# A change to a kernel

A Trainium2 kernel in Tile. Each change is traced through the code before it is run; then its result is given, and at the end why.

## The inputs

From the reference program:

~~~python
D_MODEL = 1024
BATCH = 1
SEQ = 256
DEPTH = 1
DEC_BATCH = 1
DEC_SEQ = 256
PAST_LEN = 128
GRID_W = 64
N_MEM = 256
MLSTM_HEADS = 4
MLSTM_DH = D_MODEL // 8
MLSTM_W = MLSTM_HEADS * MLSTM_DH
MLSTM_CHUNK = 128
ATTN_DH = 128
ATTN_HEADS = D_MODEL // ATTN_DH
KV_HEADS = 2
ATTN_GROUP = ATTN_HEADS // KV_HEADS
ATTN_W = ATTN_HEADS * ATTN_DH
Q_BLOCK = 128
ROPE_AXIS_DIM = ATTN_DH // 2
ROPE_THETA = 10000.0
MEM_HEADS = 4
MEM_DH = 128
MEM_W = MEM_HEADS * MEM_DH
N_BRANCH = 3
D_FF = ((8 * D_MODEL // 3 + 127) // 128) * 128
CONV_W = 3
DEEPNORM_ALPHA = (2.0 * DEPTH) ** 0.25
DEEPNORM_BETA = (8.0 * DEPTH) ** -0.25
LN_EPS = 1e-5
IN_SPLITS = (MLSTM_W, MLSTM_W, MLSTM_W, MLSTM_W, 4 * MLSTM_HEADS,
             ATTN_W, KV_HEADS * ATTN_DH, KV_HEADS * ATTN_DH, MEM_W, N_BRANCH * D_MODEL)
IN_W = sum(IN_SPLITS)
kernel_name = "hybrid_mlstm_gqa_mem_encoder"
~~~

The reference program's inputs, by name, type and shape:

~~~text
x_prompt: float32 [1, 256, 1024]
x_sample: float32 [1, 256, 1024]
mem_prompt: float32 [1, 256, 1024]
mem_sample: float32 [1, 256, 1024]
ln_in_g: float32 [1024]
ln_in_b: float32 [1024]
w_in: float32 [1, 1024, 7184]
mlstm_gate_bias: float32 [1, 16]
mlstm_conv_w: float32 [1, 3, 1024]
mlstm_conv_b: float32 [1, 1024]
mlstm_norm_g: float32 [1, 512]
attn_q_norm_g: float32 [1, 128]
attn_k_norm_g: float32 [1, 128]
w_mem_kv: float32 [1, 1024, 1024]
w_branch_mlstm: float32 [1, 512, 1024]
w_branch_attn: float32 [1, 1024, 1024]
w_branch_mem: float32 [1, 512, 1024]
w_out: float32 [1, 1024, 1024]
ln1_g: float32 [1, 1024]
ln1_b: float32 [1, 1024]
w_ffn_up: float32 [1, 1024, 5632]
ffn_conv_w: float32 [1, 3, 5632]
ffn_conv_b: float32 [1, 5632]
w_ffn_down: float32 [1, 2816, 1024]
ln2_g: float32 [1, 1024]
ln2_b: float32 [1, 1024]
~~~

## The kernel

This version passes the check below.

~~~python
import math
from collections import deque
from contextlib import ExitStack
import numpy as np
import concourse.bass as bass
import concourse.tile as tile
from concourse import mybir
from concourse.masks import make_identity
from concourse._compat import with_exitstack
F32 = mybir.dt.float32
F32R = mybir.dt.float32r
AF = mybir.ActivationFunctionType
ALU = mybir.AluOpType
AX = mybir.AxisListType
P = 128
D = 1024
KT = D // P
T = 256
NT = 512
NTT = NT // P
HM = 4
HA = 8
HC = 4
DH = 128
DFF = 2816
NF = DFF // P
EPS = 1e-5
ALPHA = 2.0 ** 0.25
SCALE = DH ** -0.5
NEG = -1.0e30
MAX_EXP = 88.7
C_QK, C_V, C_QA, C_KV, C_QC, C_G = 0, 1024, 2064, 3088, 3600, 4112
LOOKAHEAD = 3
NW = 6
NA = 62
EARLY = 2
WARM = 2
class Encoder:
    def __init__(self, ctx, tc, io):
        self.tc, self.nc, self.io = tc, tc.nc, io
        pool = lambda name, bufs, **kw: ctx.enter_context(tc.tile_pool(name=name, bufs=bufs, **kw))
        self.cst = pool("cst", 1)
        self.wraw = pool("wraw", 3)
        self.whl = pool("whl", NW)
        self.acts = pool("acts", NA)
        self.vpool = pool("vpool", 1)
        self.small = pool("small", 2)
        self.pd = pool("pd", 4, space=bass.MemoryType.PSUM)
        self.pa = pool("pa", 4, space=bass.MemoryType.PSUM)
        self.dram = pool("dram", 1, space=bass.MemoryType.DRAM)
        self.jobs = []
        self.side = deque()
    def a(self, name, dtype=F32):
        return self.acts.tile([P, 512], dtype, tag="a", name=name)
    def ps(self, name, dense=False):
        if dense:
            return self.pd.tile([P, 512], F32, tag="pd", name=name)
        return self.pa.tile([P, 512], F32, tag="pa", name=name)
    def sm(self, shape, tag, bufs=2):
        return self.small.tile(shape, F32, tag=tag, name=tag, bufs=bufs)
    def split(self, src, name, scale=None):
        nc = self.nc
        hi, lo = self.a(f"{name}h", F32R), self.a(f"{name}l", F32R)
        n = src.free_size()
        h, l = hi[:, :n], lo[:, :n]
        if scale is None:
            nc.scalar.copy(h, src)
            nc.vector.tensor_tensor(l, src, h.bitcast(F32), op=ALU.subtract)
        else:
            nc.scalar.activation(h, src, AF.Copy, scale=scale)
            nc.vector.scalar_tensor_tensor(
                l, src, scale, h.bitcast(F32), op0=ALU.mult, op1=ALU.subtract
            )
        return hi, lo
    def load_chunk(self, w, k0, nk, c0, ncol):
        nc = self.nc
        n = nk * ncol
        raw = self.wraw.tile([P, 1024], F32, tag="raw", name="raw")
        nc.sync.dma_start(
            raw[:, :n].rearrange("p (k c) -> p k c", k=nk),
            w[k0 * P : (k0 + nk) * P, c0 : c0 + ncol].rearrange("(k p) c -> p k c", p=P),
        )
        return raw
    def split_chunk(self, raw, nk, ncol, pieces):
        nc = self.nc
        n = nk * ncol
        hi = self.whl.tile([P, 1024], F32R, tag="hi", name="whi")
        lo = self.whl.tile([P, 1024], F32R, tag="lo", name="wlo")
        for i in range(pieces):
            s = slice(i * n // pieces, (i + 1) * n // pieces)
            nc.scalar.copy(hi[:, s], raw[:, s])
            nc.vector.tensor_tensor(lo[:, s], raw[:, s], hi[:, s].bitcast(F32), op=ALU.subtract)
        return [t[:, :n].rearrange("p (k c) -> p k c", k=nk) for t in (hi, lo)]
    def rsqrt(self, out, in_):
        self.nc.gpsimd.tensor_tensor(
            out, in_, self.mhalf.to_broadcast(list(in_.shape)), op=ALU.pow
        )
    def tr(self, out, in_):
        self.nc.tensor.transpose(out.bitcast(F32R), in_, self.identr)
    def mm3(self, ps, lh, ll, rh, rl, first, last):
        mm = self.nc.tensor.matmul
        mm(ps, lh, rh, start=first, stop=False)
        mm(ps, lh, rl, start=False, stop=False)
        mm(ps, ll, rh, start=False, stop=last)
    def stat(self, chunk, sub, x, evac, name, k0=0):
        def run():
            wh, wl = chunk()
            ps = self.ps(name, dense=True)
            nk = wh.shape[1]
            c = slice(sub * P, sub * P + P)
            for k in range(nk):
                xh, xl = x[k0 + k]
                self.mm3(ps, wh[:, k, c], wl[:, k, c], xh, xl, k == 0, k == nk - 1)
            evac(ps)
        return run
    def chunk(self, *args):
        return Chunk(self, args)
    def add_stat(self, w, c0, ntile, x, evac, name):
        nk = len(x)
        per = max(1, 1024 // (nk * P))
        for i in range(ntile):
            if i % per == 0:
                ch = self.chunk(w, 0, nk, c0 + i * P, per * P)
            self.jobs.append(([ch], self.stat(ch.get, i % per, x, lambda p, i=i: evac(i, p), f"{name}{i}")))
    def add_nat(self, w, c0, ncol, x, evac, name):
        nk = len(x)
        box = {}
        for c in range(nk // 2):
            ch = self.chunk(w, 2 * c, 2, c0, ncol)
            def run(c=c, ch=ch):
                wh, wl = ch.get()
                for t in range(NTT):
                    if c == 0:
                        box[t] = self.ps(f"{name}{t}", dense=True)
                    ts = slice(t * P, t * P + P)
                    for kk in range(2):
                        k = 2 * c + kk
                        xh, xl = x[k]
                        mm = self.nc.tensor.matmul
                        o = box[t][:, :ncol]
                        mm(o, xh[:, ts], wh[:, kk, :], start=(k == 0), stop=False)
                        mm(o, xh[:, ts], wl[:, kk, :], start=False, stop=False)
                        mm(o, xl[:, ts], wh[:, kk, :], start=False, stop=(k == nk - 1))
                    if c == nk // 2 - 1:
                        evac(t, box[t])
            self.jobs.append(([ch], run))
    def add(self, fn):
        self.jobs.append(([], fn))
    def flush(self):
        while self.side:
            self.side.popleft()()
    def add_flush(self):
        self.jobs.append((None, self.flush))
    def run_jobs(self):
        jobs = self.jobs
        nxt = 0
        flushes = [i for i, j in enumerate(jobs) if j[0] is None] + [len(jobs)]
        last = {}
        for i, (chunks, _) in enumerate(jobs):
            for c in chunks or ():
                last[id(c)] = i
        live = lambda i: sum(1 for c in made if last[id(c)] >= i)
        made = []
        for i, (chunks, run) in enumerate(jobs):
            while nxt < len(jobs) and nxt <= i + LOOKAHEAD:
                new = [c for c in jobs[nxt][0] or () if c not in made]
                if nxt > i and live(i) + len(new) > NW:
                    break
                for c in new:
                    c.get()
                    made.append(c)
                nxt += 1
            run()
            left = next(f for f in flushes if f >= i) - i
            for _ in range(-(-len(self.side) // max(1, left))):
                if self.side:
                    self.side.popleft()()
        self.jobs = []
    def constants(self):
        nc, io, cst = self.nc, self.io, self.cst
        tmp = self.a("tmp")[:, :P]
        make_identity(nc, tmp)
        self.identr = cst.tile([P, P], F32R, name="identr")
        nc.scalar.copy(self.identr, tmp)
        self.ident = self.identr.bitcast(F32)
        self.anti = cst.tile([P, P], F32, name="anti")
        nc.gpsimd.memset(self.anti, 0.0)
        nc.gpsimd.affine_select(
            out=self.anti, in_=self.anti, compare_op=ALU.not_equal, fill=1.0,
            base=-(P - 1), pattern=[[1, P]], channel_multiplier=1,
        )
        self.mhalf = cst.tile([P, 1], F32, name="mhalf")
        nc.vector.memset(self.mhalf, -0.5)
        self.mask = []
        for sgn in (1, -1):
            m = cst.tile([P, P], F32, name=f"mask{sgn}")
            nc.gpsimd.memset(m, 0.0)
            nc.gpsimd.affine_select(
                out=m, in_=m, compare_op=ALU.is_ge, fill=NEG,
                base=0, pattern=[[sgn, P]], channel_multiplier=-sgn,
            )
            self.mask.append(m)
    def late_constants(self):
        nc, io, cst = self.nc, self.io, self.cst
        rows = self.a("rows")[:56, :].rearrange("p (j c) -> p j c", j=4)
        nc.vector.memset(rows, 0.0)
        for j in range(3):
            nc.sync.dma_start(rows[0:44, j, :], io["ffn_conv_w"][0, j].rearrange("(f p) -> f p", p=P))
            nc.sync.dma_start(rows[44:52, j, :], io["mlstm_conv_w"][0, j].rearrange("(f p) -> f p", p=P))
        nc.sync.dma_start(rows[0:44, 3, :], io["ffn_conv_b"][0].rearrange("(f p) -> f p", p=P))
        nc.sync.dma_start(rows[44:52, 3, :], io["mlstm_conv_b"][0].rearrange("(f p) -> f p", p=P))
        nc.sync.dma_start(rows[52:56, 0, :], io["mlstm_norm_g"][0].rearrange("(f p) -> f p", p=P))
        ps = self.ps("colp")
        for j in range(4):
            nc.tensor.transpose(ps[:, j * 56 : j * 56 + 56], rows[:, j, :], self.ident[:56, :56])
        self.col = cst.tile([P, 4, 56], F32, name="col")
        nc.vector.tensor_copy(self.col, ps[:, :224].rearrange("p (j f) -> p j f", j=4))
        self.ng = cst.tile([P, HM], F32, name="ng")
        nc.vector.tensor_scalar(self.ng, self.col[:, 0, 52:56], 0.25, None, op0=ALU.mult)
        self.gbias = cst.tile([P, 16], F32, name="gbias")
        nc.sync.dma_start(self.gbias, io["mlstm_gate_bias"][0].partition_broadcast(P))
        rope = self.a("rope").rearrange("p (c k d) -> p c k d", c=2, k=2)
        nc.sync.dma_start(rope, io["rope"].rearrange("(c p) k d -> p c k d", p=P))
        self.rope = {}
        for which, nm in (("q", "attn_q_norm_g"), ("k", "attn_k_norm_g")):
            g = self.a("gn")[:, :P]
            nc.sync.dma_start(g, io[nm][0].partition_broadcast(P))
            tb = cst.tile([P, 2, 2, P], F32, name=f"rope{which}")
            for c in range(2):
                nc.vector.tensor_tensor(tb[:, c, 0, :], rope[:, c, 0, :], g, op=ALU.mult)
                o = tb[:, c, 1, :].rearrange("p (x s d) -> p x s d", x=2, s=2)
                i = rope[:, c, 1, :].rearrange("p (x s d) -> p x s d", x=2, s=2)
                gg = g.rearrange("p (x s d) -> p x s d", x=2, s=2)
                for s in range(2):
                    nc.vector.tensor_tensor(o[:, :, s, :], i[:, :, s, :], gg[:, :, 1 - s, :], op=ALU.mult)
            self.rope[which] = tb
    def gains(self, g, b):
        out = []
        for v in (g, b):
            v = v[0] if len(v.shape) == 2 else v
            t = [self.a("gain") for _ in range(2)]
            for h in range(2):
                self.nc.sync.dma_start(t[h], v[h * 512 : h * 512 + 512].partition_broadcast(P))
            out.append(t)
        return out
    def norm_stats(self, y, tag="ln", bufs=2, st=None):
        nc = self.nc
        if st is None:
            st = self.sm([P, 2, 6], "lnst")
            for h in range(2):
                nc.vector.bn_stats(st[:, h, :], y[h])
        mv = self.sm([P, 4], f"{tag}mv", bufs)
        nc.vector.bn_aggr(mv[:, 0:2], st.rearrange("p a b -> p (a b)"))
        nc.vector.tensor_scalar(mv[:, 2:3], mv[:, 1:2], EPS, None, op0=ALU.add)
        self.rsqrt(mv[:, 3:4], mv[:, 2:3])
        return mv
    def layer_norm(self, y, gb, st=None, share=False):
        nc = self.nc
        mv = self.norm_stats(y, st=st)
        own = range(1 if share else 2)
        for h in own:
            nc.vector.scalar_tensor_tensor(
                y[h], y[h], mv[:, 0:1], gb[0][h], op0=ALU.subtract, op1=ALU.mult
            )
        if share:
            self.shift(mv)
            self.standardise(y, mv, (1,))
            self.gain_rows(y, gb, (1,))
        for h in own:
            nc.vector.scalar_tensor_tensor(
                y[h], y[h], mv[:, 3:4], gb[1][h], op0=ALU.mult, op1=ALU.add
            )
    def standardise(self, y, mv, halves=(0, 1)):
        for h in halves:
            self.nc.scalar.activation(y[h], y[h], AF.Identity, bias=mv[:, 2:3], scale=mv[:, 3:4])
    def shift(self, mv):
        self.nc.vector.scalar_tensor_tensor(
            mv[:, 2:3], mv[:, 0:1], -1.0, mv[:, 3:4], op0=ALU.mult, op1=ALU.mult
        )
    def gain_rows(self, y, gb, halves=(0, 1)):
        for h in halves:
            self.nc.gpsimd.tensor_tensor(y[h], y[h], gb[0][h], op=ALU.mult)
            self.nc.gpsimd.tensor_tensor(y[h], y[h], gb[1][h], op=ALU.add)
    def load_row(self, pair, t, name):
        r = [self.a(f"{name}{t}{h}") for h in range(2)]
        self.fill_row(pair, t, r)
        return r
    def fill_row(self, pair, t, r):
        for h in range(2):
            self.nc.sync.dma_start(
                r[h], pair[t // 2][0, (t % 2) * P : (t % 2) * P + P, h * 512 : h * 512 + 512]
            )
    def turn_part(self, rows, ts, out, name, fs=(0, KT), affine=None):
        nc = self.nc
        n = len(ts) * P
        per = 512 // n
        cs = slice(ts[0] * P, ts[0] * P + n)
        for f0 in range(fs[0], fs[1], per):
            ps = self.ps(f"{name}p{f0}")
            src_of = {}
            for j in range(per):
                f = f0 + j
                for i, t in enumerate(ts):
                    src = rows[t][f // 4][:, (f % 4) * P : (f % 4) * P + P]
                    nc.tensor.transpose(ps[:, j * n + i * P : j * n + i * P + P], src, self.ident)
            for j in range(per):
                if f0 + j not in out:
                    out[f0 + j] = (self.a(f"{name}{f0 + j}h", F32R), self.a(f"{name}{f0 + j}l", F32R))
                hi = out[f0 + j][0][:, cs]
                if affine is None:
                    nc.scalar.copy(hi, ps[:, j * n : j * n + n])
                else:
                    f = f0 + j
                    z = src_of[f] = self.a("affine")[:, :n]
                    nc.scalar.activation(
                        z, ps[:, j * n : j * n + n], AF.Identity,
                        bias=affine[1][:, f : f + 1], scale=affine[0][:, f : f + 1],
                    )
                    nc.vector.tensor_copy(hi, z)
            for j in range(per):
                hi, lo = [z[:, cs] for z in out[f0 + j]]
                src = src_of[f0 + j] if affine else ps[:, j * n : j * n + n]
                (nc.gpsimd if affine else nc.vector).tensor_tensor(lo, src, hi.bitcast(F32), op=ALU.subtract)
    def attend(self, heads, qparts, kparts, v, hT):
        nc = self.nc
        units = [(h, g) for h in heads for g in range(2)]
        q, prob, probT, o = {}, {}, {}, {}
        def scores(h, g):
            ps = self.ps(f"sc{h}{g}")
            kh, kl = kparts(h)
            qh, ql = q[h]
            ks = slice(g * T, g * T + T)
            for qt in range(2):
                qs = slice(g * T + qt * P, g * T + qt * P + P)
                self.mm3(ps[:, qt * T : qt * T + T], qh[:, qs], ql[:, qs], kh[:, ks], kl[:, ks], True, True)
            s3 = ps.rearrange("p (a b) -> p a b", a=2)
            nm = self.sm([P, 2], "nmax", 4)
            nc.vector.tensor_reduce(nm, s3, axis=AX.X, op=ALU.max, negate=True)
            p = self.a("prob")
            rs = self.sm([P, 2], "rsum", 4)
            for qt in range(2):
                nc.scalar.activation(
                    p[:, qt * T : qt * T + T], s3[:, qt, :], AF.Exp,
                    bias=nm[:, qt : qt + 1], accum_out=rs[:, qt : qt + 1],
                )
            nc.vector.reciprocal(rs, rs)
            for qt in range(2):
                nc.vector.tensor_scalar(
                    p[:, qt * T : qt * T + T], p[:, qt * T : qt * T + T],
                    rs[:, qt : qt + 1], None, op0=ALU.mult,
                )
            pr = self.a("probr", F32R)
            nc.sync.dma_start(pr.bitcast(F32), p)
            prob[h, g] = pr
        def turn(h, g):
            p = prob.pop((h, g))
            pt = self.ps(f"pt{h}{g}")
            for kt in range(2):
                for qt in range(2):
                    self.tr(
                        pt[:, kt * T + qt * P : kt * T + qt * P + P],
                        p[:, qt * T + kt * P : qt * T + kt * P + P],
                    )
            probT[h, g] = self.split(pt, "probT")
        def values(h, g):
            ph, pl = probT.pop((h, g))
            if g == 0:
                o[h] = self.ps(f"o{h}")
            for kt in range(2):
                ks = slice(kt * T, kt * T + T)
                vh, vl = v(h, g, kt)
                self.mm3(o[h][:, g * T : g * T + T], vh, vl, ph[:, ks], pl[:, ks], kt == 0, kt == 1)
            if g == 1:
                hT[h] = self.split(o.pop(h), f"att{h}", scale=0.5)
        steps = []
        n = len(units)
        for i in range(-1, n + 2):
            def f(i=i):
                if i + 1 < n and units[i + 1][1] == 0:
                    q[units[i + 1][0]] = qparts(units[i + 1][0])
                if i >= 2:
                    values(*units[i - 2])
                if 0 <= i - 1 < n:
                    turn(*units[i - 1])
                if 0 <= i < n:
                    scores(*units[i])
            steps.append(f)
        return steps
    def ev_conv_silu(self, out):
        def f(i, ps):
            nc = self.nc
            w = [self.col[:, j, 44 + i : 45 + i] for j in range(4)]
            y = self.a("mcv")
            self.conv(y, ps, w)
            th = self.a("mth")
            nc.scalar.activation(th, y, AF.Tanh, scale=0.5)
            o = self.a(f"mqk{i}")
            nc.vector.scalar_tensor_tensor(o, th, 1.0, y, op0=ALU.add, op1=ALU.mult)
            out[i] = o
        return f
    def conv(self, y, ps, w):
        nc = self.nc
        nc.scalar.activation(y, ps, AF.Identity, bias=w[3], scale=w[1])
        y3 = y.rearrange("p (g t) -> p g t", g=2)
        p3 = ps.rearrange("p (g t) -> p g t", g=2)
        nc.vector.scalar_tensor_tensor(
            y3[:, :, 1:T], p3[:, :, 0 : T - 1], w[0], y3[:, :, 1:T], op0=ALU.mult, op1=ALU.add
        )
        nc.vector.scalar_tensor_tensor(
            y3[:, :, 0 : T - 1], p3[:, :, 1:T], w[2], y3[:, :, 0 : T - 1], op0=ALU.mult, op1=ALU.add
        )
    def mlstm_inputs(self):
        nc = self.nc
        self.vx = []
        for t in range(NTT):
            v = self.vpool.tile([P, HM, DH + 1], F32, name=f"vx{t}")
            nc.gpsimd.memset(v[:, :, DH : DH + 1], 1.0)
            self.vx.append(v)
        self.oT = {}
        self.gates = {}
    def ev_vog(self, b):
        def f(t, ps):
            nc = self.nc
            vx = self.vx[t]
            if b == 0:
                nc.scalar.copy(vx[:, 0:3, 0:DH], ps[:, 0:384].rearrange("p (h d) -> p h d", h=3))
                return
            if b == 1:
                nc.scalar.copy(vx[:, 3, 0:DH], ps[:, 0:P])
                self.oT[t] = self.a(f"oT{t}")
                nc.scalar.activation(self.oT[t][:, 0:200], ps[:, P:328], AF.Tanh, scale=0.5)
                return
            nc.scalar.activation(self.oT[t][:, 200:512], ps[:, 0:312], AF.Tanh, scale=0.5)
            if t == 0:
                self.gt = self.a("gates")
                nc.gpsimd.memset(self.gt, 0.0)
            g = self.gt[:, t * P : t * P + P].rearrange("p (d y h) -> p d y h", d=2, y=2)
            for d in range(2):
                nc.vector.tensor_tensor(
                    g[:, d, :, 4 * d : 4 * d + 4],
                    ps[:, 312 + 8 * d : 320 + 8 * d].rearrange("p (y h) -> p y h", y=2),
                    self.gbias[:, 8 * d : 8 * d + 8].rearrange("p (y h) -> p y h", y=2),
                    op=ALU.add,
                )
            self.gates[t] = g
        return f
    def mlstm_steps(self, qk, hT):
        nc = self.nc
        steps = []
        S = {}
        def rows():
            ps = self.ps("rows")
            for g in range(2):
                for c in range(2):
                    o = ps[0:64, (2 * g + c) * P : (2 * g + c + 1) * P]
                    fwd = self.gates[2 * g + c][:, 0].rearrange("p y h -> p (y h)")
                    bwd = self.gates[2 * g + 1 - c][:, 1].rearrange("p y h -> p (y h)")
                    nc.tensor.matmul(o, fwd, self.ident, start=True, stop=False)
                    nc.tensor.matmul(o, bwd, self.anti, start=False, stop=True)
            li = ps[0:8, :]
            tile8 = lambda n: self.a(n)[0:8, :]
            keep, drop = tile8("m_keep"), tile8("m_drop")
            for z, bulk, head in ((keep, 1.0, 0.0), (drop, 0.0, NEG)):
                nc.gpsimd.memset(z, bulk)
                nc.gpsimd.memset(z.rearrange("p (a b) -> p a b", a=4)[:, :, 0:1], head)
            fp, e, lf = tile8("m_fp"), tile8("m_e"), tile8("m_lf")
            nc.scalar.copy(fp, ps[32:40, :])
            nc.scalar.activation(e, fp, AF.Abs)
            nc.scalar.activation(e, e, AF.Exp, scale=-1.0)
            nc.scalar.activation(e, e, AF.Ln, bias=1.0)
            nc.vector.scalar_tensor_tensor(lf, fp, 0.0, e, op0=ALU.min, op1=ALU.subtract)
            bl, c, cm = tile8("m_bl"), tile8("m_c"), tile8("m_cm")
            nc.vector.tensor_tensor_scan(bl, keep, lf, 0.0, op0=ALU.mult, op1=ALU.add)
            nc.vector.tensor_tensor(c, li, bl, op=ALU.subtract)
            nc.vector.tensor_tensor_scan(cm, drop, c, 0.0, op0=ALU.add, op1=ALU.max)
            v4 = lambda t: t.rearrange("p (g c i) -> p g c i", g=2, c=2)
            blv, cv, cmv = v4(bl), v4(c), v4(cm)
            cx = self.cst.tile([8, 2], F32, name="m_cx")
            mp = self.cst.tile([8, 2], F32, name="m_mp")
            nc.vector.tensor_scalar(cx, cmv[:, :, 0, P - 1], 0.0, None, op0=ALU.max)
            nc.vector.tensor_tensor(mp, blv[:, :, 0, P - 1], cx, op=ALU.add)
            M = tile8("m_M")
            Mv = v4(M)
            nc.vector.tensor_scalar(Mv[:, :, 0, :], cmv[:, :, 0, :], 0.0, None, op0=ALU.max)
            wt = tile8("m_wt")
            wv = v4(wt)
            for g in range(2):
                nc.vector.tensor_scalar(Mv[:, g, 1, :], cmv[:, g, 1, :], mp[:, g : g + 1], None, op0=ALU.max)
                nc.vector.tensor_scalar(wv[:, g, 0, :], cv[:, g, 0, :], cx[:, g : g + 1], None, op0=ALU.subtract)
                nc.vector.tensor_scalar(
                    wv[:, g, 1, :], Mv[:, g, 1, :], mp[:, g : g + 1], -1.0, op0=ALU.subtract, op1=ALU.mult
                )
            nc.scalar.activation(wt, wt, AF.Exp)
            fl, nM = tile8("m_fl"), e
            nc.vector.tensor_tensor(fl, bl, M, op=ALU.add)
            nc.vector.tensor_scalar(fl, fl, -MAX_EXP, None, op0=ALU.max)
            nc.scalar.activation(fl, fl, AF.Exp, scale=-1.0)
            nc.vector.tensor_scalar(nM, M, -1.0, None, op0=ALU.mult)
            S["rows"] = (c, wt, fl, nM)
        def columns():
            ps = self.ps("colsT")
            for i, q in enumerate(S["rows"]):
                for ch in range(4):
                    j = i * 4 + ch
                    nc.tensor.transpose(ps[:, j * 8 : j * 8 + 8], q[:, ch * P : ch * P + P], self.ident[:8, :8])
            cols = self.cst.tile([P, 4, 4, 8], F32, name="m_cols")
            nc.scalar.copy(cols.rearrange("p a b c -> p (a b c)"), ps[:, 0:128])
            S["cols"] = cols
        def flipped():
            cols = S["cols"]
            ps2 = self.ps("colsB")
            flip = self.cst.tile([P, 16, 4], F32, name="m_flip")
            nc.vector.tensor_copy(flip, cols.rearrange("p a b c -> p (a b) c")[:, :, 4:8])
            nc.tensor.matmul(ps2[:, 0:64], self.anti, flip.rearrange("p a b -> p (a b)"), start=True, stop=True)
            bcols = self.cst.tile([P, 4, 4, 4], F32, name="m_bcols")
            nc.scalar.copy(bcols.rearrange("p a b c -> p (a b c)"), ps2[:, 0:64])
            S["bcols"] = bcols
            nat = self.cst.tile([P, 4, 2, 4], F32, name="m_nat")
            for t in range(NTT):
                for d in range(2):
                    nc.gpsimd.tensor_copy(nat[:, t, d, :], colq(3, d, t))
            S["nat"] = nat
        def colq(q, d, t):
            if d == 0:
                return S["cols"][:, q, t, 0:4]
            return S["bcols"][:, q, t ^ 1, :]
        def spread():
            ps = self.ps("natT")
            nc.tensor.transpose(ps[0:32, 0:P], S["nat"].rearrange("p a b c -> p (a b c)"), self.ident)
            r = self.cst.tile([32, P], F32, name="m_natT")
            nc.scalar.copy(r, ps[0:32, 0:P])
            md = self.dram.tile([NTT, 2, 512], F32, name="md")
            nc.sync.dma_start(md.rearrange("a b (h c) -> (a b h) c", h=HM), r)
            S["md"] = md
            load(0)
        def load(t):
            for d in range(2):
                p = S["p", t, d] = self.a("pw")
                nc.sync.dma_start(p, S["md"][t, d].partition_broadcast(P))
        idle = lambda: None
        steps += [rows, *[idle] * 5, columns, *[idle] * 3, flipped, *[idle] * 3, spread, idle, idle]
        def state(g, d):
            t = 2 * g + d
            def f():
                ps = self.ps(f"kn{t}")
                for h in range(HM):
                    nc.tensor.transpose(ps[:, h * P : h * P + P], qk[4 + h][:, t * P : t * P + P], self.ident)
                kw = self.a("kw")
                w = colq(1, d, t)
                for h in range(HM):
                    nc.vector.tensor_scalar(
                        kw[:, h * P : h * P + P], ps[:, h * P : h * P + P], w[:, h : h + 1], SCALE * 0.25,
                        op0=ALU.mult, op1=ALU.mult,
                    )
                C = self.vpool.tile([P, HM, DH + 1], F32, tag="C", name=f"C{g}{d}", bufs=2)
                for hp in range(2):
                    pc = self.ps(f"C{g}{d}{hp}")
                    for j in range(2):
                        h = 2 * hp + j
                        nc.tensor.matmul(
                            pc[:, j * 129 : j * 129 + 129], kw[:, h * P : h * P + P], self.vx[t][:, h, :],
                            start=True, stop=True,
                        )
                    nc.scalar.copy(
                        C[:, 2 * hp : 2 * hp + 2, :], pc[:, 0:258].rearrange("p (h d) -> p h d", h=2)
                    )
                S["C", g, d] = C
            return f
        def weights(t, d):
            def f():
                p = S["p", t, d]
                p3 = p.rearrange("p (h t) -> p h t", h=HM)
                nc.gpsimd.tensor_tensor(
                    p3, p3, self.mask[d].unsqueeze(1).to_broadcast([P, HM, P]), op=ALU.add
                )
                cc = colq(0, d, t)
                for h in range(HM):
                    nc.scalar.activation(
                        p[:, h * P : h * P + P], p[:, h * P : h * P + P], AF.Exp, bias=cc[:, h : h + 1]
                    )
            return f
        def qkt(t):
            def f():
                ps = self.ps(f"st{t}")
                for h in range(HM):
                    nc.tensor.matmul(
                        ps[:, h * P : h * P + P], qk[4 + h][:, t * P : t * P + P], qk[h][:, t * P : t * P + P],
                        start=True, stop=True,
                    )
                for d in range(2):
                    p = S["p", t, d]
                    nc.vector.scalar_tensor_tensor(p, ps, SCALE * 0.25, p, op0=ALU.mult, op1=ALU.mult)
            return f
        def out(t, h):
            g, c = t // 2, t % 2
            ds = 0 if c == 1 else 1
            def f():
                ps = self.ps(f"num{t}{h}")
                for d in range(2):
                    nc.tensor.matmul(
                        ps[:, d * 129 : d * 129 + 129], S["p", t, d][:, h * P : h * P + P], self.vx[t][:, h, :],
                        start=True, stop=True,
                    )
                nc.tensor.matmul(
                    ps[:, 258:387], qk[h][:, t * P : t * P + P], S["C", g, ds][:, h, :], start=True, stop=True
                )
                if h == 0:
                    S["h", t] = self.a(f"hm{t}")
                nd = self.sm([P, 129], "mnd", 3)
                nc.scalar.activation(nd, ps[:, 258:387], AF.Copy, scale=colq(1, ds, t)[:, h : h + 1])
                nc.vector.tensor_tensor(nd, nd, ps[:, ds * 129 : ds * 129 + 129], op=ALU.add)
                do = 1 - ds
                den = self.sm([P, 2], "mden", 3)
                nc.scalar.activation(den[:, 0:1], nd[:, 128:129], AF.Abs)
                nc.scalar.activation(den[:, 1:2], ps[:, do * 129 + 128 : do * 129 + 129], AF.Abs)
                nc.vector.tensor_tensor(den[:, 0:1], den[:, 0:1], colq(2, ds, t)[:, h : h + 1], op=ALU.max)
                nc.vector.tensor_tensor(den[:, 1:2], den[:, 1:2], colq(2, do, t)[:, h : h + 1], op=ALU.max)
                nc.vector.reciprocal(den, den)
                hs = S["h", t][:, h * P : h * P + P]
                nc.vector.tensor_scalar(nd[:, 0:128], nd[:, 0:128], den[:, 0:1], None, op0=ALU.mult)
                nc.vector.scalar_tensor_tensor(
                    hs, ps[:, do * 129 : do * 129 + 128], den[:, 1:2], nd[:, 0:128], op0=ALU.mult, op1=ALU.add
                )
            return f
        def norm(t):
            def f():
                hm = S["h", t]
                mv = self.sm([P, HM, 2], "hmv")
                for h in range(HM):
                    st = self.sm([P, 6], "hst", 4)
                    nc.vector.bn_stats(st, hm[:, h * P : h * P + P])
                    nc.vector.bn_aggr(mv[:, h, :], st)
                r = self.sm([P, HM], "hr")
                nc.vector.tensor_scalar(r, mv[:, :, 1], EPS, None, op0=ALU.add)
                self.rsqrt(r, r)
                for h in range(HM):
                    nc.vector.tensor_scalar(
                        hm[:, h * P : h * P + P], hm[:, h * P : h * P + P], mv[:, h, 0:1], r[:, h : h + 1],
                        op0=ALU.subtract, op1=ALU.mult,
                    )
                nc.vector.scalar_tensor_tensor(hm, self.oT[t], 1.0, hm, op0=ALU.add, op1=ALU.mult)
            return f
        def turn(h):
            def f():
                ps = self.ps(f"hmT{h}")
                for t in range(NTT):
                    nc.tensor.transpose(
                        ps[:, t * P : t * P + P], S["h", t][:, h * P : h * P + P], self.ident
                    )
                hT[h] = self.split(ps, f"hm{h}", scale=self.ng[:, h : h + 1])
            return f
        steps += [state(0, d) for d in range(2)]
        for t in range(NTT + 1):
            if t < NTT:
                steps += [weights(t, 0), weights(t, 1), qkt(t)]
                if t + 1 < NTT:
                    steps.append(lambda t=t: load(t + 1))
            if t > 0:
                steps += [out(t - 1, h) for h in range(HM)]
                steps.append(norm(t - 1))
            if t == 2:
                steps += [state(1, d) for d in range(2)]
        self.turns = [turn(h) for h in range(HM)]
        return steps
    def ev_rope(self, parts):
        def f(t, ps):
            nc = self.nc
            x = self.a("rx")
            nc.scalar.copy(x, ps)
            for col, nh, which, sink, (mul, add) in parts:
                n = nh * P
                xs = x[:, col : col + n]
                if which is None:
                    sink(t, xs)
                    continue
                def step(xs=xs, n=n, nh=nh, which=which, sink=sink, mul=mul, add=add):
                    x3 = xs.rearrange("p (h d) -> p h d", h=nh)
                    t1 = self.a("rt1")
                    t2 = self.a("rt2")
                    nc.scalar.activation(t1[:, :n], xs, AF.Square)
                    ss = self.sm([P, 4], "rss", 3)
                    nc.vector.tensor_reduce(
                        ss[:, :nh], t1[:, :n].rearrange("p (h d) -> p h d", h=nh), axis=AX.X, op=ALU.add
                    )
                    nc.vector.tensor_scalar(ss[:, :nh], ss[:, :nh], mul, add, op0=ALU.mult, op1=ALU.add)
                    self.rsqrt(ss[:, :nh], ss[:, :nh])
                    tb = self.rope[which][:, t % 2]
                    nc.vector.tensor_tensor(
                        t1[:, :n].rearrange("p (h d) -> p h d", h=nh), x3,
                        tb[:, 0, :].unsqueeze(1).to_broadcast([P, nh, P]), op=ALU.mult,
                    )
                    for s in range(2):
                        pick = lambda z, s: z.rearrange("p (h x s d) -> p h x s d", h=nh, x=2, s=2)[:, :, :, s, :]
                        tbs = tb[:, 1, :].rearrange("p (x s d) -> p x s d", x=2, s=2)[:, :, s, :]
                        nc.vector.tensor_tensor(
                            pick(t2[:, :n], s), pick(xs, 1 - s),
                            tbs.unsqueeze(1).to_broadcast([P, nh, 2, 32]), op=ALU.mult,
                        )
                    nc.vector.tensor_tensor(t1[:, :n], t1[:, :n], t2[:, :n], op=ALU.add)
                    for h in range(nh):
                        nc.vector.tensor_scalar(
                            t2[:, h * P : h * P + P], t1[:, h * P : h * P + P], ss[:, h : h + 1], None, op0=ALU.mult
                        )
                    sink(t, t2)
                self.side.append(step)
        return f
    def build(self):
        nc, io = self.nc, self.io
        w_in, w_kv = io["w_in"][0], io["w_mem_kv"][0]
        self.constants()
        xs = (io["x_prompt"], io["x_sample"])
        x, xT = {}, {}
        xmv = {}
        def x_stats(t):
            xmv[t] = self.norm_stats(x[t], "x", NTT)
        def x_norm(t):
            self.shift(xmv[t])
            self.standardise(x[t], xmv[t])
        mems = (io["mem_prompt"], io["mem_sample"])
        mem, memT, vps = {}, {}, {}
        vchunk = [self.chunk(w_kv, 2 * c, 2, 512, 512) for c in range(4)]
        def v_part(t, cs):
            if t not in vps:
                vps[t] = self.ps(f"vc{t}", dense=True)
            ts = slice(t * P, t * P + P)
            for c in cs:
                w = vchunk[c].get(2)
                for xi, wi in ((0, 0), (1, 0), (0, 1)):
                    for kk in range(2):
                        nc.tensor.matmul(
                            vps[t], memT[2 * c + kk][xi][:, ts], w[wi][:, kk, :],
                            start=(c + kk + xi + wi == 0), stop=(wi == 1 and 2 * c + kk == KT - 1),
                        )
            if cs[-1] == 3:
                vc[t] = self.split(vps[t], f"vc{t}")
        kcT, vc = {}, {}
        def ev_split(out, name, scale=None):
            def f(i, ps):
                out[i] = self.split(ps, f"{name}{i}", scale)
            return f
        for t in range(NTT):
            mem[t] = self.load_row(mems, t, "mem")
            if t < 2:
                vchunk[t].load()
        x[0] = self.load_row(xs, 0, "x")
        vchunk[2].load()
        rows = self.a("lnrows")[: 2 * KT, :P]
        for i, n in enumerate(("ln_in_g", "ln_in_b")):
            nc.sync.dma_start(rows[i * KT : i * KT + KT, :], io[n].rearrange("(f p) -> f p", p=P))
        x[1] = self.load_row(xs, 1, "x")
        engines = {mybir.EngineType.Activation, mybir.EngineType.DVE, mybir.EngineType.PE}
        with self.tc.manual_schedule(engines=engines):
            warm = self.ps("warm")[:, 0:P]
            keep_warm = lambda n: [
                nc.tensor.matmul(warm, self.ident, self.ident, start=True, stop=True) for _ in range(n)
            ]
            keep_warm(5)
            self.turn_part(mem, [0], memT, "mT0")
            vchunk[0].get(2)
            keep_warm(WARM)
            self.turn_part(mem, [1], memT, "mT1")
            v_part(0, [0])
            v_part(1, [0])
            v_part(0, [1])
            v_part(1, [1])
            vchunk[3].load()
            for t in (2, 3):
                self.turn_part(mem, [t], memT, f"mT{t}")
                v_part(t, [0, 1])
                x[t] = self.load_row(xs, t, "x")
            memT = [memT[k] for k in range(KT)]
            self.add_stat(w_kv, 0, HC, memT, ev_split(kcT, "kcT"), "kc")
            kc = [j[0][0] for j in self.jobs]
            vchunk[2].get(2)
            x_stats(0)
            vchunk[3].get(2)
            x_stats(1)
            x_norm(0)
            kc[0].get()
            ps = self.ps("lncol")
            nc.tensor.transpose(ps[:, : 2 * KT], rows, self.ident[: 2 * KT, : 2 * KT])
            lncol = self.cst.tile([P, 2, KT], F32, name="lncol")
            nc.scalar.copy(lncol.rearrange("p a b -> p (a b)"), ps[:, : 2 * KT])
            for t in range(NTT):
                v_part(t, [2])
            x_norm(1)
            for t in range(NTT):
                v_part(t, [3])
            kc[1].get()
            x_stats(2)
            x_stats(3)
            x_norm(2)
            x_norm(3)
            mem.clear()
            for i, (_, run) in enumerate(self.jobs):
                if i < 2:
                    kc[i + 2].get()
                else:
                    f = (i - 2) * 4
                    self.turn_part(x, range(NTT), xT, f"xT{i}", (f, f + 4), (lncol[:, 0], lncol[:, 1]))
                run()
        self.jobs = []
        x.clear()
        xT = [xT[k] for k in range(KT)]
        self.side.append(self.late_constants)
        qcT = {}
        hcT, haT, hmT = {}, {}, {}
        self.add_stat(w_in, C_QC, HC, xT, ev_split(qcT, "qcT", SCALE), "qc")
        def cross():
            self.side.extend(
                self.attend(
                    range(HC), lambda h: qcT.pop(h), lambda h: kcT[h],
                    lambda h, g, kt: [z[:, h * P : h * P + P] for z in vc[2 * g + kt]], hcT,
                )
            )
        self.add(cross)
        kT, va = {}, {}
        qrot = {}
        def rows_of(key):
            def sink(t, r):
                qrot[key, t] = r
            return sink
        def turned(key, h, name):
            ps = self.ps(f"rT{key}{h}")
            for t in range(NTT):
                nc.tensor.transpose(ps[:, t * P : t * P + P], qrot[key, t][:, h * P : h * P + P], self.ident)
            return self.split(ps, name)
        def v_sink(t, r):
            if t % 2 == 0:
                va[t // 2] = [self.a(f"va{t // 2}", F32R) for _ in range(2)]
            hi, lo = [z[:, (t % 2) * T : (t % 2) * T + T] for z in va[t // 2]]
            nc.scalar.copy(hi, r)
            nc.gpsimd.tensor_tensor(lo, r, hi.bitcast(F32), op=ALU.subtract)
        one_q, one_k = (1.0, DH * EPS), (1.0 / DH, EPS)
        self.add_nat(
            w_in, C_KV, 512, xT,
            self.ev_rope([(0, 2, "k", rows_of("k"), one_k), (256, 2, None, v_sink, one_k)]), "kv",
        )
        self.add_nat(w_in, C_QA, 512, xT, self.ev_rope([(0, 4, "q", rows_of("q0"), one_q)]), "qa")
        self.add_nat(w_in, C_QA + 512, 512, xT, self.ev_rope([(0, 4, "q", rows_of("q1"), one_q)]), "qb")
        def attention():
            for h in range(2):
                self.side.append(lambda h=h: kT.update({h: turned("k", h, f"kT{h}")}))
            self.side.extend(
                self.attend(
                    range(HA), lambda h: turned(f"q{h // 4}", h % 4, "qT"), lambda h: kT[h // 4],
                    lambda h, g, kt: [
                        z[:, kt * T + (h // 4) * P : kt * T + (h // 4) * P + P] for z in va[g]
                    ], haT,
                )
            )
        self.add(attention)
        merged = {}
        sig = {}
        def ev_gate(i, ps):
            sig[i] = self.a("gate")
            nc.scalar.activation(sig[i], ps, AF.Tanh, scale=0.5)
        def ev_branch(first, last):
            def f(i, ps):
                s = sig[i]
                if first:
                    merged[i] = self.a(f"mg{i}")
                    nc.vector.scalar_tensor_tensor(merged[i], s, 1.0, ps, op0=ALU.add, op1=ALU.mult)
                    return
                nc.vector.scalar_tensor_tensor(s, s, 1.0, ps, op0=ALU.add, op1=ALU.mult)
                nc.vector.tensor_tensor(merged[i], merged[i], s, op=ALU.add)
                if last:
                    merged[i] = self.split(merged[i], f"mgs{i}")
            return f
        def branch(n, w, hT, nk, first, last, name, flush=False):
            a, b = [], []
            keep, self.jobs = self.jobs, a
            self.add_stat(w_in, C_G + n * D, KT, xT, ev_gate, f"g{name}")
            self.jobs = b
            self.add_stat(w, 0, KT, [LazyPair(hT, i) for i in range(nk)], ev_branch(first, last), f"b{name}")
            self.jobs = keep
            if flush:
                self.jobs += a[:2]
                self.add_flush()
                self.jobs.append(a[2])
                self.add(lambda: [f() for f in self.turns])
                self.add(load_y)
                self.jobs.append(b[0])
                a, b = a[3:] + [None] * 2, b[1:]
            for i, (p, q) in enumerate(zip(a, b)):
                self.jobs += [j for j in ((q, p) if flush else (p, q)) if j]
        branch(2, io["w_branch_mem"][0], hcT, HC, True, False, "c")
        qk = {}
        self.add(self.mlstm_inputs)
        self.add_stat(w_in, C_QK, 8, xT, self.ev_conv_silu(qk), "qk")
        for b, (c0, n) in enumerate(((C_V, 384), (C_V + 384, 328), (C_V + 712, 328))):
            self.add_nat(w_in, c0, n, xT, self.ev_vog(b), f"vog{b}")
        self.add_flush()
        self.add(lambda: self.side.extend(self.mlstm_steps(qk, hmT)))
        branch(1, io["w_branch_attn"][0], haT, HA, False, False, "a")
        y = {}
        def load_y():
            gb = self.gains(io["ln_in_g"], io["ln_in_b"])
            for t in range(NTT):
                y[t] = []
                for h in range(2):
                    r = self.a(f"y{t}{h}")
                    y[t].append(r)
                self.fill_row(xs, t, y[t])
                self.standardise(y[t], xmv[t])
                self.gain_rows(y[t], gb)
        branch(0, io["w_branch_mlstm"][0], hmT, HM, False, True, "m", True)
        self.run_jobs()
        w_out = io["w_out"][0]
        mT = [merged[i] for i in range(KT)]
        def residual(t, h, ps):
            nc.vector.scalar_tensor_tensor(y[t][h], y[t][h], ALPHA, ps, op0=ALU.mult, op1=ALU.add)
        self.add(lambda: y.update(gb=self.gains(io["ln1_g"], io["ln1_b"])))
        self.add_nat(w_out, 0, 512, mT, lambda t, ps: residual(t, 0, ps), "o0")
        half = [self.chunk(w_out, 2 * c, 2, 512, 512) for c in range(4)]
        w_up = io["w_ffn_up"][0]
        x2T = {}
        def second_half(t):
            def f():
                ps = self.ps(f"o1{t}", dense=True)
                ts = slice(t * P, t * P + P)
                for k in range(KT):
                    wh, wl = half[k // 2].get()
                    xh, xl = mT[k]
                    mm = nc.tensor.matmul
                    mm(ps, xh[:, ts], wh[:, k % 2, :], start=(k == 0), stop=False)
                    mm(ps, xh[:, ts], wl[:, k % 2, :], start=False, stop=False)
                    mm(ps, xl[:, ts], wh[:, k % 2, :], start=False, stop=(k == KT - 1))
                residual(t, 1, ps)
                self.layer_norm(y[t], y["gb"])
                if t == 2:
                    self.turn_part(y, [0, 1], x2T, "x2T")
            return f
        for c in range(4):
            self.jobs.append((half, second_half(c)))
        hf, hs, up = {}, {}, {}
        def ev_up(f, which):
            def ev(i, ps):
                w = [self.col[:, j, which * NF + f : which * NF + f + 1] for j in range(4)]
                u = self.a("up")
                self.conv(u, ps, w)
                if which == 0:
                    nc.scalar.activation(u, u, AF.Gelu_apprx_tanh)
                    up[f] = u
                    return
                hf[f] = self.a(f"hf{f}")
                nc.vector.tensor_tensor(hf[f], up[f], u, op=ALU.mult)
            return ev
        x2s = [LazyPair(x2T, k) for k in range(KT)]
        early = [(f, which) for f in range(EARLY) for which in range(2)]
        eps = {}
        for g in range(2):
            for f, which in early:
                if g == 0:
                    eps[f, which, "w"] = self.chunk(w_up, 0, KT, which * DFF + f * P, P)
                ch = eps[f, which, "w"]
                def run(g=g, f=f, which=which, ch=ch):
                    if g == 0:
                        eps[f, which] = self.ps(f"ue{f}{which}", dense=True)
                    elif (f, which) == early[0]:
                        self.turn_part(y, [2, 3], x2T, "x2T")
                    ps = eps[f, which]
                    wh, wl = ch.get()
                    gs = slice(g * T, g * T + T)
                    for k in range(KT):
                        xh, xl = x2T[k]
                        self.mm3(ps[:, gs], wh[:, k], wl[:, k], xh[:, gs], xl[:, gs], k == 0, k == KT - 1)
                    if g == 1:
                        ev_up(f, which)(0, ps)
                self.jobs.append(([ch], run))
        def down_split(f):
            if f not in hs:
                hs[f] = self.split(hf[f], f"hs{f}")
        for f in range(EARLY, NF):
            if f == NF - 1:
                self.add(lambda: [down_split(z) for z in range(3)])
            self.add_stat(w_up, f * P, 1, x2s, ev_up(f, 0), f"ua{f}")
            self.add_stat(w_up, DFF + f * P, 1, x2s, ev_up(f, 1), f"ub{f}")
        w_dn = io["w_ffn_down"][0]
        acc = {}
        z = {}
        TAIL = 4
        def down_mm(f, t, half, wh, wl):
            down_split(f)
            xh, xl = hs[f]
            ts, cs = slice(t * P, t * P + P), slice(half * 512, half * 512 + 512)
            o = acc[t, half]
            mm = nc.tensor.matmul
            mm(o, xh[:, ts], wh[:, 0, cs], start=(f == 0), stop=False)
            mm(o, xh[:, ts], wl[:, 0, cs], start=False, stop=False)
            mm(o, xl[:, ts], wh[:, 0, cs], start=False, stop=(f == NF - 1))
        dn = [self.chunk(w_dn, f, 1, 0, D) for f in range(NF)]
        def down(f):
            def run():
                if f == 0:
                    for t in range(NTT):
                        for half in range(2):
                            acc[t, half] = self.ps(f"dn{t}{half}", dense=(t >= 2))
                for z in range(f, min(f + 3, NF)):
                    down_split(z)
                wh, wl = dn[f].get()
                for t in range(NTT):
                    for half in range(2):
                        down_mm(f, t, half, wh, wl)
            return run
        def tail():
            gb2 = self.gains(io["ln2_g"], io["ln2_b"])
            parts = {f: dn[f].get() for f in range(NF - TAIL, NF)}
            for t in range(NTT):
                st = self.sm([P, 2, 6], "lnst")
                for half in range(2):
                    for f in range(NF - TAIL, NF):
                        down_mm(f, t, half, *parts[f])
                    residual(t, half, acc[t, half])
                    nc.vector.bn_stats(st[:, half, :], y[t][half])
                self.layer_norm(y[t], gb2, st, t < NTT - 1)
                dst = io["out"][t // 2]
                for half in range(2):
                    nc.sync.dma_start(
                        dst[0, (t % 2) * P : (t % 2) * P + P, half * 512 : half * 512 + 512], y[t][half]
                    )
        for f in range(NF - TAIL):
            self.jobs.append(([dn[f]], down(f)))
        self.jobs.append((dn[NF - TAIL :], tail))
        self.run_jobs()
class Chunk:
    def __init__(self, enc, args):
        self.enc, self.args, self.raw, self.parts = enc, args, None, None
    def load(self):
        if self.raw is None:
            self.raw = self.enc.load_chunk(*self.args)
    def get(self, pieces=1):
        if self.parts is None:
            self.load()
            self.parts = self.enc.split_chunk(self.raw, self.args[2], self.args[4], pieces)
            self.raw = True
        return self.parts
class LazyPair:
    def __init__(self, d, i):
        self.d, self.i = d, i
    def __iter__(self):
        return iter(self.d[self.i])
@with_exitstack
def encoder(ctx: ExitStack, tc: tile.TileContext, io):
    Encoder(ctx, tc, io).build()
_INS = [
    "x_prompt", "x_sample", "mem_prompt", "mem_sample", "ln_in_g", "ln_in_b", "w_in",
    "mlstm_gate_bias", "mlstm_conv_w", "mlstm_conv_b", "mlstm_norm_g", "attn_q_norm_g",
    "attn_k_norm_g", "w_mem_kv", "w_branch_mlstm", "w_branch_attn", "w_branch_mem", "w_out",
    "ln1_g", "ln1_b", "w_ffn_up", "ffn_conv_w", "ffn_conv_b", "w_ffn_down", "ln2_g", "ln2_b",
]
def _rope_table():
    t = np.arange(T)
    inv = (10000.0 ** (-np.arange(0, 64, 2, dtype=np.float64) / 64)).astype(np.float32)
    out = np.zeros((T, 2, DH), np.float32)
    for axis, pos in enumerate((t // 64, t % 64)):
        ang = (pos.astype(np.float32)[:, None] * inv).astype(np.float64)
        c, s = np.cos(ang).astype(np.float32), np.sin(ang).astype(np.float32)
        o = axis * 64
        out[:, 0, o : o + 32] = out[:, 0, o + 32 : o + 64] = c
        out[:, 1, o : o + 32], out[:, 1, o + 32 : o + 64] = -s, s
    return out
def kernel(**inputs):
    import concourse.bacc as _bacc
    from concourse.bass_utils import run_bass_kernel_spmd as _run
    nc = _bacc.Bacc("TRN2", target_bir_lowering=False, num_devices=1)
    arrays = {n: np.ascontiguousarray(inputs[n]) for n in _INS}
    arrays["rope"] = _rope_table()
    io = {
        n: nc.dram_tensor(f"in_{n}", a.shape, mybir.dt.from_np(a.dtype), kind="ExternalInput").ap()
        for n, a in arrays.items()
    }
    io["out"] = [
        nc.dram_tensor(f"out_{i}", (1, T, D), F32, kind="ExternalOutput").ap() for i in range(2)
    ]
    with tile.TileContext(nc) as tc:
        encoder(tc, io)
    r = _run(nc, [{f"in_{n}": a for n, a in arrays.items()}], core_ids=[0])
    return tuple(r.results[0][f"out_{i}"] for i in range(2))
~~~

## The check

Each version is built for the chip and then run in the instruction-level simulator with its race detector on. The run must end, and the outputs must be finite and agree with the reference within bounds. A version can fail by a data race, a semaphore race, a deadlock, NaN or inf, wrong values, a read of memory that it has not written, or a refusal by the build. The simulator fills memory that was never written with NaN and refuses most reads of bytes that still belong to an earlier tile. Tile gives a tile its slot at its first write; tiles of one tag take their slots in the order in which the code first writes them, while other ready work may be reordered; a deadlock over slots is found when the kernel is built. The race detector takes semaphore waits and drains, with what follows from them, as order. Queue order serves between TensorE's matmuls and transposes, except in the row-tile case below; on another engine it does not order a compute instruction's write after an earlier compute instruction's read, whatever the distance. It also counts as data races, when nothing orders them, two engines on one PSUM bank and 32-partition quadrant, reads included; two matmuls from different row tiles of one tiling mode into one bank and quadrant; and two Pool instructions in which different Q7 cores both read or both write the same 16 partitions, the cores being counted from each operand's start partition. A wait on an engine's compute instruction covers its earlier compute instructions. Most reads of SBUF or PSUM bytes last written under another tensor's name are refused, padding included.

## Change 1, to the kernel above

~~~diff
--- before.py
+++ after.py
@@ -350,7 +350,7 @@
                     rs[:, qt : qt + 1], None, op0=ALU.mult,
                 )
             pr = self.a("probr", F32R)
-            nc.sync.dma_start(pr.bitcast(F32), p)
+            nc.gpsimd.dma_start(pr.bitcast(F32), p)
             prob[h, g] = pr
         def turn(h, g):
             p = prob.pop((h, g))
@@ -818,12 +818,13 @@
         qrot = {}
         def rows_of(key):
             def sink(t, r):
-                qrot[key, t] = r
+                qrot[key, t] = c = self.a("rtr", F32R)
+                nc.gpsimd.dma_start(c.bitcast(F32), r)
             return sink
         def turned(key, h, name):
             ps = self.ps(f"rT{key}{h}")
             for t in range(NTT):
-                nc.tensor.transpose(ps[:, t * P : t * P + P], qrot[key, t][:, h * P : h * P + P], self.ident)
+                self.tr(ps[:, t * P : t * P + P], qrot[key, t][:, h * P : h * P + P])
             return self.split(ps, name)
         def v_sink(t, r):
             if t % 2 == 0:
~~~

### Trace

1. The hunks.
- Hunk 1, `scores`: the copy `p` → `pr.bitcast(F32)` moves from the SP queue to the GpSimd queue. It touches two tiles of tag "a", [128, 512], and a DMA semaphore. No shape changes.
- Hunk 2, `sink` in `rows_of`: a new F32R tile "rtr" of tag "a", [128, 512], filled by a GpSimd DMA from the whole of `r`; `qrot[key, t]` now holds the copy. Keys "k", "q0", "q1", t = 0..3: 12 new tiles.
- Hunk 3, `turned`: the transpose goes through `self.tr`, with an F32R view of the "pa" PSUM tile, the F32R input and `identr`.

2. Hunk 1, legality. Source and destination views are both F32, SBUF to SBUF, so the copy is plain. The Trainium skill, "DMA: Bandwidth & Descriptors", lets GpSimd issue direct DMAs through SWDGE, and no PSUM operand is involved. Each row is 512 × 4 = 2048 contiguous bytes over 128 partitions, a small descriptor count.

3. Hunk 1, bytes and order. Is `p` fully written? `nc.scalar.activation(p[:, qt * T : qt * T + T], ...)` runs qt = 0, 1 with T = 256: columns 0..255 and 256..511. All 512 are written, then scaled by VectorE. Tile makes the DMA wait on those writers and makes the transposes in `turn` wait on the DMA's completion; the dependency follows from the tile accesses, whichever queue issues it. The DMA's neighbours on GpSimd, such as `rsqrt`, the `v_sink` subtract and memsets, touch neither `p` nor `pr`. VectorE perf modes can delay descriptor writing, which costs time only. This hunk closes.

4. Hunk 2, what `r` is. In `ev_rope`, a part with `which` set ends in `sink(t, t2)`, where `t2 = self.a("rt2")` is the whole [128, 512] tile, unsliced. The new line `nc.gpsimd.dma_start(c.bitcast(F32), r)` therefore reads columns 0..511 of `t2`. Shapes match on both sides, so the copy is well formed.

5. Who writes `t2`? With `n = nh * P`:
- `pick(t2[:, :n], s)` for s = 0, 1 writes columns 0..n−1;
- `t2[:, h * P : h * P + P]` for h in `range(nh)` rewrites the same columns.
Nothing else writes `t2`.
For "q0" and "q1" the part is `(0, 4, "q", ...)`: nh = 4, n = 512, h = 0..3 covers 0..511. For t = 0..3 alike the DMA reads only written bytes.

6. For "k" the part is `(0, 2, "k", rows_of("k"), one_k)`: nh = 2, n = 256. The writes cover columns 0..255, bytes 0..1023 of each partition. Columns 256..511, bytes 1024..2047, are never written under this `rt2`. Does any line close this? The second part, `(256, 2, None, v_sink, ...)`, reads `x[:, 256:512]` of "rx" and writes `va`; it does not touch `t2`. There is no memset of `t2`.

7. The earlier reader was `turned("k", h, ...)` with h = 0, 1: columns 0..127 and 128..255, inside the written range. The new DMA is the first access to the upper half. It happens in the "k" rope step of t = 0, and again at t = 1, 2, 3.

8. What those bytes hold. Tag "a" has `NA = 62` slots. Before "kv" come 8 "mem" tiles, 8 "x" tiles, 16 `memT`, 16 `xT`, 8 `vc`, 8 `kcT` and 8 `qcT`: already 72 tiles, more than 62, so slots are being reused. The upper half of `rt2` most likely belongs to an earlier tile, and the simulator refuses that read. In a slot never used, it is unwritten memory. Either way the read is of bytes this tile has not written, on every schedule.

9. Slots. Could the extra tiles deadlock tag "a" at build time? Each "rtr" replaces `rt2` as the long-lived copy: `rt2` is now released once its DMA completes, where it was held until `turned`. The long-lived count stays 12, and the transient growth is about one tile per step in flight. The exact peak against 62 cannot be formed by hand. A slot deadlock is possible if the peak was at the limit, but no count shows it. Pool sizes are unchanged.

10. Hunk 3. `out.bitcast(F32R)` is a 4-byte view of PSUM; input and `identr` are both F32R. Transposes t = 0..3 fill columns 0..511 of one bank, all on TensorE with full 128-row tiles, and nothing accumulates. `self.split(ps, name)` has ScalarE then VectorE read the bank, ordered through `h`. The columns read from "rtr" are h·128 onward, all written by the DMA. Whether an F32R transpose rounds its input, the Trainium skill does not say; a loss of precision in q and k would show only at the final comparison.

11. Weighing. The read in steps 6 to 8 is certain and comes at the first "k" rope step. The slot deadlock of step 9 would come earlier but is only possible; a precision error from step 10 would come later. The forecast is a refused read of `rt2[:, 256:512]` by the new GpSimd DMA.

Verdict before the run: it reads memory that it has not written, or goes out of bounds (chance of passing: 4 in 100).

### Result

The version read memory that it had not written, or went out of bounds.

~~~text
RuntimeError: Attempt to read data for sbuf tensor rt2_1540 (id: 255) accessed memory that's potentially conflicting with
  - probTh_1264 (line 54, id: 214)
~~~

## Trying a fix

Steps 6 and 8 found this: `rt2_1540` (id 255) is the "k" tile written only to column 255, and `probTh_1264` (id 214) last owned the rest. A repair must pass and copy only `n` columns; a memset would merely hide the excess.

~~~diff
--- before.py
+++ after.py
@@ -702,5 +702,5 @@
                             t2[:, h * P : h * P + P], t1[:, h * P : h * P + P], ss[:, h : h + 1], None, op0=ALU.mult
                         )
-                    sink(t, t2)
+                    sink(t, t2[:, :n])
                 self.side.append(step)
         return f
@@ -820,5 +820,5 @@
             def sink(t, r):
                 qrot[key, t] = c = self.a("rtr", F32R)
-                nc.gpsimd.dma_start(c.bitcast(F32), r)
+                nc.gpsimd.dma_start(c[:, : r.shape[1]].bitcast(F32), r)
             return sink
         def turned(key, h, name):
~~~

The "k" copies now read and write columns 0..255, all that `turned` uses for h = 0, 1; the "q0" and "q1" copies still cover 512. The build already got past slot allocation, and no tile or first write is added. The remaining risk is precision of the F32R transposes of q and k, though `probr` already takes that path with a hi/lo split after it, so a pass is likely. Chance of passing: 90 in 100.

The patched version passed the check.

The run confirms that narrowing the read closes the fault (the patched version was not run on a chip). It cures it and gives up no overlap and no part of the change; hunks 1 and 3 were never tested alone. "A repair must pass and copy only `n` columns" is too strong: slicing inside `sink` by key would also do, and, in the "k" part alone, a `memset` of `t2[:, n:]` before the copy would make those bytes written ones, at the cost of an extra write.

## Why change 1 failed

The deciding rule is the check's: most reads of SBUF or PSUM bytes last written under another tensor's name are refused, as this DMA's was. In the passing kernel the same `sink(t, t2)` was harmless, because `turned("k", h, ...)` reads only the columns that the "k" part writes.

The message does not say which part its tile belongs to. It must be "k", since the "q" parts write the whole tile, and for them `t2[:, :n]` is still all of it.

By the code, only the checker objects: the access stays inside the tile and the stale half of "rtr" is never consumed (not run on a chip).

The trace in hindsight. The forecast was right, and by the real cause. Steps 4 to 7 decided it, and they hold. Step 8's count holds too (8 + 8 + 16 + 16 + 8 + 8 + 8 = 72 against 62 slots), and the message confirms a reused slot. Step 9 left the slot deadlock open; the failing run got past the build, so there was none. Step 10 left F32R rounding open; the patched version keeps `self.tr` in `turned` and the GpSimd DMA in `scores`, so the outputs with both are within bounds in the simulator, which settles nothing about the chip.

To carry over. When a change adds a read of a tile or widens one, compute the written columns for every caller's width (here nh = 2 against nh = 4) and compare them with the range that is read.
